# A change to a kernel

A Trainium2 kernel in raw Bass. Each change is traced through the code before it is run; then its result is given, and at the end why.

## The inputs

From the reference program:

~~~python
D_MODEL = 1024
BATCH = 1
SEQ = 256
DEPTH = 2
CHUNK = 64
N_MIXERS = 2
D_FF = 256 * ((8 * D_MODEL // 3 + 255) // 256)
RMS_EPS = 1e-6
L2_EPS = 1e-6
SC_WIDTH = 3
GDN_HEAD_DIM = 128
GDN_K_HEADS = D_MODEL // 128
GDN_V_HEADS = 2 * GDN_K_HEADS
GDN_KEY_DIM = GDN_K_HEADS * GDN_HEAD_DIM
GDN_VAL_DIM = GDN_V_HEADS * GDN_HEAD_DIM
GDN_CONV_WIDTH = 4
GDN_CONV_DIM = 2 * GDN_KEY_DIM + GDN_VAL_DIM
GDN_IN_DIM = GDN_CONV_DIM + GDN_VAL_DIM + 2 * GDN_V_HEADS
N_SC_LAYERS = (DEPTH + 1) // 2
N_GDN_LAYERS = DEPTH // 2
N_NORMS = 6
DEPTH_2 = 1
NSA_HEADS = 8
NSA_KV_HEADS = 2
NSA_HEAD_DIM = 64
NSA_GROUP = NSA_HEADS // NSA_KV_HEADS
NSA_WIDTH = NSA_HEADS * NSA_HEAD_DIM
CMP_BLOCK = 32
CMP_STRIDE = 16
SLC_BLOCK = 64
SLC_TOPK = 16
WINDOW = 512
Q_BLOCK = 128
FORCE_SCORE = 1e4
NEG_INF = -1e30
RWKV_HEADS = 8
RWKV_HEAD_DIM = 64
RWKV_WIDTH = RWKV_HEADS * RWKV_HEAD_DIM
DECAY_RANK = 64
ICLR_RANK = 64
VRES_RANK = 32
GATE_RANK = 128
LNX_EPS = 1e-5 * RWKV_HEAD_DIM
EPS = 1e-6
def setup_inputs(seed=0):
    out = dict(first_inputs(seed))
    for name, value in second_inputs(seed + 1).items():
        if name != "x":
            out[name + "_2"] = value
    return out
def setup_inputs(seed=0):
    import zlib
    import numpy as np
    out = dict(_drawn_inputs(seed))
    spreads = {}
    factors = {'gdn_dt_bias': 53.976,
     'gdn_norm_w': 4.634,
     'qk_gain_2': 8.0,
     'cmp_pe_2': 7.28,
     'rwkv_w_up_2': 4.495,
     'rwkv_k_k_2': 34.162,
     'rwkv_k_a_2': 3.441,
     'rwkv_ln_w_2': 3.864,
     'rwkv_ln_b_2': 23.71,
     'gdn_a_log': 8.0}
    for name, (base, spread) in spreads.items():
        noise = np.random.default_rng([zlib.crc32(name.encode()), seed]).standard_normal(out[name].shape)
        drawn = base * np.exp(spread * noise) if base else spread * noise
        out[name] = __import__('jax').numpy.asarray(drawn.astype(out[name].dtype))
    for name, factor in factors.items():
        out[name] = (out[name] * factor).astype(out[name].dtype)
    return out
~~~

## The kernel

This version passes the check below. Parts that the changes do not touch are left out, as marked.

~~~python
from contextlib import ExitStack
import numpy as np
import concourse.bass as bass
from concourse import mybir
F32 = mybir.dt.float32
F32R = mybir.dt.float32r
ALU = mybir.AluOpType
ACT = mybir.ActivationFunctionType
AX = mybir.AxisListType
P = 128
SEQ = 256
TB = SEQ // P
# ... lines 13 to 20 left out
ROWS = 2
RAWS, HIGHS = 10, 6
AHEAD = HIGHS - 1
GW = 512
def column_rows(ins):
    def rows(ap):
# ... lines 27 to 43 left out
def weight_groups(ins):
    g = []
    def halves(name, w, off, step, n, piece, k):
# ... lines 47 to 155 left out
def build(nc, ins, out, stages):
# ... lines 157 to 160 left out
    def add_tiles(gi, k0, k1):
        rows = groups[gi][4] if groups[gi][3] < GW // 4 and len(groups[gi][2]) == 1 else ROWS
# ... lines 163 to 184 left out
    with ctx:
# ... lines 186 to 206 left out
        ident = sb("ident", [P, P])
# ... lines 208 to 238 left out
        acc0, acc1, tr, aux = ([p[:, i, :] for i in range(2)] for p in pairs)
        acc = [acc0, acc1]
        banks = acc0 + acc1 + aux
# ... lines 242 to 286 left out
        class Carve:
            def __init__(self, start, size):
                self.at, self.end = start, start + size
# ... lines 290 to 300 left out
        place, earlier, count = [], [], [0] * 6
# ... lines 302 to 329 left out
        def at_acc(gi, tb):
            return banks[place[gi][tb]]
# ... lines 332 to 345 left out
        def load(sp, t):
# ... lines 347 to 357 left out
            rows = w.rearrange("(k p) c -> p k c", p=P)[:, k0:k0 + kn, :]
            for h in range(2):
                if len(cols) == 2:
                    sp.dma_start(dst[:, :, h * piece:(h + 1) * piece], rows[:, :, cols[h]:cols[h] + piece]).then_inc(landed[t % RAWS], 16)
                else:
                    ks = slice(h * kn // 2, (h + 1) * kn // 2)
                    sp.dma_start(dst[:, ks, :], rows[:, ks, cols[0]:cols[0] + n]).then_inc(landed[t % RAWS], 16)
# ... lines 365 to 388 left out
        def tile_products(pe, t, tb, xa, xb, before=None):
# ... lines 390 to 411 left out
        def products(pe, gi, xa, xb, before=None, at_=None, then=None, at2=None, then2=None):
# ... lines 413 to 419 left out
        def turned_products(pe, gi, two, then={}, second_pair=None):
            k = groups[gi][4]
            for i, t in enumerate(tiles_of[gi]):
# ... lines 423 to 426 left out
                for c in range(4):
# ... lines 428 to 430 left out
                    for kk in range(kn):
                        cols = slice(kk * GW + c * P, kk * GW + (c + 1) * P)
                        nc.tensor.matmul(o, high[t % HIGHS][:, cols], xhl[:, k0 + kk, :, :].rearrange("p two t -> p (two t)"), start=(k0 + kk == 0), stop=False)
                    for kk in range(kn):
                        cols = slice(kk * GW + c * P, kk * GW + (c + 1) * P)
# ... lines 436 to 454 left out
        def last_products(pe, gi, s, xa, xb, before=None, then={}, skip=0):
# ... lines 456 to 472 left out
        def keep_clock(pe, count, bank=aux[1]):
            for _ in range(count):
                nc.tensor.matmul(bank[:, 0:P], ident[:, :], ones[:, :], start=True, stop=True)
        def turn_x(pe, s, tb, h):
# ... lines 477 to 482 left out
            for i in range(4):
                mm = nc.tensor.transpose(tr[u % 2][:, i * P:(i + 1) * P], res[:, tb, (4 * h + i) * P:(4 * h + i + 1) * P], ident[:, :])
# ... lines 485 to 633 left out
        def transpose_prod(pe, gi, u):
# ... lines 635 to 637 left out
            for c in range(2):
                for tb in range(TB):
                    mm = nc.tensor.transpose(tr[u % 2][:, c * SEQ + tb * P:c * SEQ + (tb + 1) * P],
                                             prod[gi % 2][tb][:, c * P:(c + 1) * P], ident[:, :])
# ... lines 642 to 651 left out
        def hidden_low(dve, g, u, hhc):
            dve.wait_ge(hh_ready, hhc + g + 1)
            fh, fl = (x[:, :, :].rearrange("p c t -> p (c t)") for x in (hh, hl))
            s = slice(g * 512, (g + 1) * 512)
            nc.vector.tensor_tensor(fl[:, s], tr[u % 2][:, :], fh[:, s].bitcast(F32), ALU.subtract).then_inc(tr_free[u % 2], 1)
        FG = FC // 2
        class Ffn:
            factor, half_first = 0.5, False
            def __init__(self, name, g0, vector):
                self.name, self.g0, self.gain = name, g0, vector
                self.up, self.out = first[name + "_up"], first[name + "_down"]
                self.head = self.up
                self.n, self.norm, self.sil, self.hhc = plan["pre"], plan["post"], plan["sil"], plan["hhc"]
                self.norm_unit = plan["unit"]
                self.unit = plan["unit"] + DC // 2
                self.unscaled = plan["ffn"]
                plan["ffn"] += 1
                plan["pre"] += 1
                plan["post"] += 1
                plan["unit"] += DC // 2 + (2 if self.n else 4)
                plan["sil"] += 2
                plan["hhc"] += 1
# ... lines 674 to 679 left out
            def factors_pe(self, pe):
# ... lines 681 to 683 left out
                for tb in range(TB):
                    mm = nc.tensor.transpose(tr[u % 2][:, tb * P:(tb + 1) * P], prs[:, tb:tb + 1].broadcast_to([P, P]), ident[:, :])
# ... lines 686 to 805 left out
        class ShortConv:
            factor, half_first, unscaled = 1.0, True, None
            def __init__(self):
                self.cv, self.b, self.out = first["sc_cv"], first["sc_b"], first["sc_out"]
                self.head = self.cv
                self.n, self.norm = plan["pre"], plan["post"]
                self.norm_unit = plan["unit"]
                self.unit = plan["unit"] + DC // 2
                plan["pre"] += 1
                plan["post"] += 1
                self.sil = plan["sil"]
                plan["sil"] += 8
                plan["unit"] += DC // 2 + 4 + 4
                self.g0 = lambda c: vcol("norm_g", 2 * DC + c)
            def sp(self, sp):
                gain_sp(sp, self.norm, ins["norm_g"][0, 3, :])
            def turn_y(self, pe, v):
# ... lines 823 to 827 left out
                for c in range(2):
                    for tb in range(TB):
                        mm = nc.tensor.transpose(
                            tr[u % 2][:, c * SEQ + tb * P:c * SEQ + (tb + 1) * P],
                            prod[(self.b + g) % 2][tb][:, (2 * h + c) * P:(2 * h + c + 1) * P], ident[:, :])
# ... lines 833 to 928 left out
            def pool(self, pool, nxt):
                for u in range(4):
                    pool.wait_ge(sc_hh, u + 1)
                    nc.gpsimd.tensor_tensor(hl[:, 2 * u:2 * u + 2, :].rearrange("p c t -> p (c t)"), y_fm[u % 2],
                                            hh[:, 2 * u:2 * u + 2, :].rearrange("p c t -> p (c t)").bitcast(F32),
                                            ALU.subtract).then_inc(sc_hl, 1)
                between_pool(pool, self, nxt)
# ... lines 936 to 943 stand in the diff
                self.u_psum = sem(tag + "_u_psum")
                self.t_psum = sem(tag + "_t_psum")
                self.u_ready = sem(tag + "_u_ready")
                self.t_ready = sem(tag + "_t_ready")
            def nth(self, r, l, h, levels):
                return len(self.parts) * (r * levels + l) + h + 1
            def all_done(self, r):
                return 2 * len(self.parts) * self.levels * (r + 1)
            def second(self, m, l):
                return m.rearrange("p j (k two b) -> p j k two b", two=2, b=1 << l)[:, :, :, 1, :]
            def tiles(self, h):
                for i, j in enumerate(self.parts[h]):
                    for f in range(2):
                        yield i, j, f, slice(64 * f, 64 * f + 64), slice(64 * (i % 2), 64 * (i % 2) + 64)
            def pool(self, pool, r):
                U = self.U(r)
                nc.gpsimd.tensor_copy(U[:, :, :], eye[:, :].unsqueeze(1).broadcast_to([P, U.shape[1], 64])).then_inc(self.identity, 1)
            def turned_bank(self, h, i):
                return self.bt[h][i // 8], i % 8 * 64
            def start_pe(self, pe, r, h):
                A = self.A(r)
                for i, j, f, rows, _ in self.tiles(h):
                    bank, o = self.turned_bank(h, i)
                    mm = nc.tensor.matmul(bank[rows, o:o + 64], A[rows, j, rows], ident[rows, rows], start=True, stop=True)
                mm.then_inc(self.x_psum, 1)
# ... lines 969 to 976 stand in the diff
                pe.wait_ge(self.u_ready, 2 * self.nth(r, l - 1, h, self.levels))
                self.turn_pe(U, h).then_inc(self.t_psum, 1)
                for i, j, f, rows, turned in self.tiles(h):
                    mm = nc.tensor.matmul(self.bx[h][f][turned, i // 2 * 32:(i // 2 + 1) * 32], A[rows, j, rows], self.second(U[:, :, :], l)[rows, j], start=True, stop=True)
                mm.then_inc(self.x_psum, 1)
            def u_pe(self, pe, r, l, h):
                pe.wait_ge(self.x_ready, 2 * self.nth(r, l, h, self.levels))
                pe.wait_ge(self.t_ready, self.nth(r, l - 1, h, self.levels - 1))
                for i, j, f, rows, turned in self.tiles(h):
                    mm = nc.tensor.matmul(self.bx[h][i % 2][rows, 256 + i // 2 * 32:256 + (i // 2 + 1) * 32], self.T[turned, j // 2, f, :],
# ... lines 987 to 998 stand in the diff
                mask = lvmask[:, l, :].unsqueeze(1).broadcast_to([P, n, 32])
                dve.wait_ge(self.x_psum, self.nth(r, l, h, self.levels))
                for f in range(2):
                    nc.vector.tensor_tensor(self.X[:, f, p[0] // 2:p[0] // 2 + n, :], self.bx[h][f][:, 0:n * 32].rearrange("p (j c) -> p j c", j=n), mask,
                                            ALU.mult).then_inc(self.x_ready, 1)
            def u_dve(self, dve, r, l, h):
                p, b = self.parts[h], 1 << l
                n = len(p) // 2
                dve.wait_ge(self.u_psum, self.nth(r, l - 1, h, self.levels - 1))
                for q in range(2):
                    u = self.second(self.U(r)[:, p[0] + q:p[-1] + 1:2, :], l)
                    d = self.bx[h][q][:, 256:256 + n * 32].rearrange("p (j k b) -> p j k b", j=n, b=b)
                    nc.vector.tensor_tensor(u, u, d, ALU.subtract).then_inc(self.u_ready, 1)
            def start_dve(self, dve, r, h):
                p = self.parts[h]
                n = len(p) // 2
                dve.wait_ge(self.x_psum, self.nth(r, 0, h, self.levels))
                for q in range(2):
                    for i in range(0, len(p), 8):
                        m = min(8, len(p) - i) // 2
                        x = nc.vector.tensor_tensor(self.X[:, q, p[i] // 2:p[i] // 2 + m, :],
                                                    self.bt[h][i // 8][:, 0:m * 128].rearrange("p (j q c) -> p j q c", q=2, c=64)[:, :, q, 1:64:2],
# ... lines 1021 to 1023 left out
                dve.wait_ge(self.x_ready, 2 * self.nth(r, 0, h, self.levels))
                for q in range(2):
                    u = self.U(r)[:, p[0] + q:p[-1] + 1:2, 1:64:2]
                    nc.vector.tensor_tensor(u, u, self.X[:, q, p[0] // 2:p[0] // 2 + n, :], ALU.subtract).then_inc(self.u_ready, 1)
        class GatedDelta:
# ... lines 1029 to 1041 left out
            def __init__(self):
# ... lines 1043 to 1075 left out
                self.A = [c(f"gdn_A{i}", [8, P]) for i in range(2)]
                self.T, self.X, self.X6 = c("gdn_T", [4, 2, 64]), c("gdn_X", [2, 4, 32]), c("gdn_X6", [4, 64])
# ... lines 1078 to 1089 left out
                self.U = c("gdn_U", [8, P])
# ... lines 1091 to 1145 left out
                self.g_o_psum = sem("gdn_o_psum")
                self.g_o_half = sem("gdn_o_half")
                self.g_o_ready = sem("gdn_o_ready")
                self.g_osq_ready = sem("gdn_osq_ready")
                self.g_ored = sem("gdn_ored")
                self.g_oms = sem("gdn_oms")
                self.g_orn_ready = sem("gdn_orn_ready")
                self.g_o_normed = sem("gdn_o_normed")
# ... lines 1154 to 1160 stand in the diff
                self.g_last_t_ready = sem("gdn_last_t_ready")
                self.g_last_x_ready = sem("gdn_last_x_ready")
                self.g_U_corner = sem("gdn_U_corner")
                self.g_U_diag = sem("gdn_U_diag")
            def sp(self, sp):
                gain_sp(sp, self.norm, ins["norm_g"][1, 3, :])
            def small_sp(self, sp):
                if self.norm:
# ... lines 1169 to 1188 left out
            def turn_gates_pe(self, pe):
# ... lines 1190 to 1193 left out
                for tb in range(TB):
                    mm = nc.tensor.transpose(aux[1][:, 64 + tb * n:64 + (tb + 1) * n], self.sq[0][0:n, tb * P:(tb + 1) * P],
                                             ident[0:n, 0:n])
# ... lines 1197 to 1241 left out
            def pairs_pe(self, pe, s):
                if s < 8:
# ... lines 1244 to 1248 left out
                    for c in range(2):
                        for tb in range(TB):
                            mm = nc.tensor.transpose(tr[u % 2][:, c * SEQ + tb * P:c * SEQ + (tb + 1) * P],
                                                     prod[s // 2 % 2][tb][:, (2 * (s % 2) + c) * P:(2 * (s % 2) + c + 1) * P], ident[:, :])
                    mm.then_inc(tr_ready, 1)
                if s >= 2:
# ... lines 1255 to 1262 left out
                    for tb in range(TB):
                        for c in range(2):
                            mm = nc.tensor.transpose(self.back_bank(p)[:, tb * 256 + c * P:tb * 256 + (c + 1) * P],
                                                     self.channels(p)[:, c, tb * P:(tb + 1) * P], ident[:, :])
# ... lines 1267 to 1277 left out
            def back_act(self, act, p):
                bank = self.back_bank(p)
# ... lines 1280 to 1282 left out
                nc.scalar.activation(self.sq[p % 2][:, :], bank[:, :], ACT.Square).then_inc(self.g_sq_ready, 1)
                if p >= 4:
                    nc.scalar.activation(self.kt[:, :, 2 * (p - 4):2 * (p - 4) + 2, :], bank[:, :].rearrange("p (t c d) -> p t c d", t=TB, c=2),
# ... lines 1286 to 1301 left out
            def norms_dve(self, dve, p):
                dst, B = (self.s_qs, p) if p < 4 else (self.s_ks, p - 4)
                heads, vheads = slice(2 * B, 2 * B + 2), slice(4 * B, 4 * B + 4)
                dve.wait_ge(self.g_sq_ready, p + 1)
                nc.vector.tensor_reduce(dst[:, :, heads], self.sq[p % 2][:, :].rearrange("p (t c d) -> p t c d", t=TB, c=2), AX.X,
# ... lines 1307 to 1330 left out
            def value_in_pe(self, pe, s):
# ... lines 1332 to 1340 left out
                for c in range(2):
                    for tb in range(TB):
                        mm = nc.tensor.transpose(banks[2][:, c * SEQ + tb * P:c * SEQ + (tb + 1) * P],
                                                 prod[s // 2 % 2][tb][:, (2 * (s % 2) + c) * P:(2 * (s % 2) + c + 1) * P], ident[:, :])
                mm.then_inc(self.g_v_psum, 1)
            def value_in_act(self, act, s):
# ... lines 1347 to 1349 left out
                for c in range(2):
                    nc.scalar.activation(self.cv[s % 2][:, c * SEQ:(c + 1) * SEQ], banks[2][:, c * SEQ:(c + 1) * SEQ],
                                         ACT.Copy, scale=vcol("gdn_conv", 3 * 32 + 2 * s + c)).then_inc(self.g_tap3, 1)
            def value_taps_dve(self, dve, s):
                dve.wait_ge(self.g_tap3, 2 * s + 2)
                for k in range(1, 4):
                    for c in range(2):
# ... lines 1357 to 1359 left out
                        x = nc.vector.scalar_tensor_tensor(o, banks[2][:, c * SEQ:(c + 1) * SEQ - k],
# ... lines 1361 to 1365 left out
            def value_back_pe(self, pe, s):
                pe.wait_ge(self.g_silu, s + 1)
                for tb in range(TB):
                    for c in range(2):
                        mm = nc.tensor.transpose(banks[2][:, tb * 256 + c * P:tb * 256 + (c + 1) * P],
                                                 self.cv[s % 2][:, c * SEQ + tb * P:c * SEQ + (tb + 1) * P], ident[:, :])
                mm.then_inc(self.g_t2, 1)
            def value_back_dve(self, dve, s):
# ... lines 1374 to 1377 left out
                nc.vector.tensor_tensor(self.vb[:, :, h:h + 2, :], banks[2][:, :].rearrange("p (t c d) -> p t c d", t=TB, c=2), rn,
# ... lines 1379 to 1543 left out
            def pool(self, pool, nxt):
                self.spread_pool(pool, 0)
                self.inv.pool(pool, 0)
                self.mask_pool(pool, 0)
                self.key_root_pool(pool)
                for R in range(self.NB + 1):
                    if R + 1 < self.NB:
# ... lines 1551 to 1554 left out
                        self.inv.pool(pool, R + 1)
# ... lines 1556 to 1610 left out
            def inverse_pe(self, pe, B, i):
                if i == 0:
# ... lines 1613 to 1617 left out
                    self.inv.start_pe(pe, B, 0)
                elif i < 11:
                    (self.inv.x_pe if i % 2 else self.inv.u_pe)(pe, B, (i + 1) // 2, 0)
# ... lines 1621 to 1624 left out
            def inverse_act(self, act, B, i):
                if i < 11 and i % 2:
                    self.inv.t_act(act, B, (i + 1) // 2, 0)
# ... lines 1628 to 1630 left out
            def inverse_dve(self, dve, B, i):
                if i == 0:
                    self.inv.start_dve(dve, B, 0)
                elif i < 11:
                    (self.inv.x_dve if i % 2 else self.inv.u_dve)(dve, B, (i + 1) // 2, 0)
# ... lines 1636 to 1766 left out
            def decay_act(self, act, B):
                act.wait_ge(self.g_D_psum, 2 * B + 1)
                for a in range(2):
                    nc.scalar.activation(self.A[B % 2][:, 4 * a:4 * a + 4, :].rearrange("p j s -> p (j s)"), tr[a][:, :], ACT.Exp).then_inc(self.g_D_ready, 1)
            def decay_turned_pe(self, pe, B):
                pe.wait_ge(self.g_D_ready, 2 * B + 2)
                for a in range(2):
                    for j in range(4):
                        mm = nc.tensor.transpose(tr[a][:, j * P:(j + 1) * P], self.A[B % 2][:, 4 * a + j, :], ident[:, :])
# ... lines 1776 to 1785 left out
            def grams_pe(self, pe, B):
                pe.wait_ge(self.g_DT_ready, 2 * B + 2)
                pe.wait_ge(self.g_silu, 5 + B)
                for a in range(2):
                    for tb in range(TB):
                        kf = self.kf[:, 2 * B + a, tb * P:(tb + 1) * P]
                        qf = self.qf[:, 2 * B + a, tb * P:(tb + 1) * P]
                        c = slice((2 * a + tb) * P, (2 * a + tb + 1) * P)
# ... lines 1794 to 1796 left out
            def grams_dve(self, dve, B):
# ... lines 1798 to 1800 left out
                for j in range(8):
                    a, v, tb = j // 4, j // 2 % 2, j % 2
                    A = self.A[B % 2][:, j, :]
                    nc.vector.scalar_tensor_tensor(
                        A, tr[0][:, (2 * a + tb) * P:(2 * a + tb + 1) * P], self.s_br2[:, tb, 4 * B + 2 * a + v:4 * B + 2 * a + v + 1],
                        A, ALU.mult, ALU.mult).then_inc(self.g_A_ready, 1)
# ... lines 1807 to 1813 left out
            def last_x_pe(self, pe, B):
                lo, hi = slice(0, 64), slice(64, 128)
                A, Uc = self.A[B % 2], self.Uc[B % 2]
                pe.wait_ge(self.inv.u_ready, self.inv.all_done(B))
                self.inv.turn_pe(Uc, 0).then_inc(self.g_last_t, 1)
                for j in range(8):
                    turned = slice(64 * (j % 2), 64 * (j % 2) + 64)
                    mm = nc.tensor.matmul(aux[1][turned, j // 2 * 64:(j // 2 + 1) * 64], A[hi, j, lo], Uc[hi, j, :], start=True, stop=True)
                mm.then_inc(self.g_last_x, 1)
            def last_u_pe(self, pe, B):
                pe.wait_ge(self.g_last_t_ready, B + 1)
                pe.wait_ge(self.g_last_x_ready, B + 1)
                for j in range(8):
                    turned = slice(64 * (j % 2), 64 * (j % 2) + 64)
                    mm = nc.tensor.matmul((aux[1], banks[3])[j % 2][0:64, 256 + j // 2 * 64:256 + (j // 2 + 1) * 64], self.T[turned, j // 2, 0, :],
                                          self.X6[turned, j // 2, :], start=True, stop=True)
# ... lines 1830 to 1836 stand in the diff
            def last_u_dve(self, dve, B):
                dve.wait_ge(self.g_last_u, B + 1)
                dve.wait_ge(self.g_U_diag, 2 * B + 2)
                for q in range(2):
                    nc.vector.tensor_scalar(self.U[0:64, q:8:2, 64:128], (aux[1], banks[3])[q][0:64, 256:512].rearrange("p (j c) -> p j c", c=64),
                                            -1.0, None, ALU.mult).then_inc(self.g_U_corner, 1)
            def last_diag_act(self, act, B):
                if B:
                    act.wait_ge(self.g_v1_psum, B)
                act.wait_ge(self.inv.u_ready, self.inv.all_done(B))
                for f in range(2):
                    nc.scalar.activation(self.U[:, :, 64 * f:64 * f + 64], self.Uc[B % 2][:, :, :], ACT.Copy,
                                         scale=lohi[:, f:f + 1]).then_inc(self.g_U_diag, 1)
            def values0_pe(self, pe, B):
# ... lines 1851 to 1859 left out
                for v in range(4):
                    mm = nc.tensor.matmul(tr[0][:, v * P:(v + 1) * P], self.U[:, 2 * v, :], self.vb[:, 0, 4 * B + v, :], start=True, stop=True)
# ... lines 1862 to 1904 left out
            def values1_pe(self, pe, B):
                pe.wait_ge(self.g_r_ready, 4 * B + 4)
                for v in range(4):
                    mm = nc.tensor.matmul(tr[0][:, v * P:(v + 1) * P], self.U[:, 2 * v + 1, :], self.vt[:, v, :], start=True, stop=True)
# ... lines 1909 to 1935 left out
            def mean_dve(self, dve, B):
                heads = slice(4 * B, 4 * B + 4)
                for tb in range(TB):
                    dve.wait_ge(self.g_osq_ready, 2 * B + tb + 1)
                    dve.wait_ge(self.g_qe_ready, 1)
                    nc.vector.tensor_reduce(self.oss[:, tb, heads], self.vn[:, tb], AX.X, ALU.add).then_inc(self.g_ored, 1)
# ... lines 1942 to 1944 left out
            def root_pool(self, pool, B):
                heads = slice(4 * B, 4 * B + 4)
# ... lines 1947 to 1961 left out
            def turn_pe(self, pe, B, h):
# ... lines 1963 to 1966 left out
                for c in range(2):
                    for tb in range(TB):
                        mm = nc.tensor.transpose(tr[u % 2][:, c * SEQ + tb * P:c * SEQ + (tb + 1) * P],
                                                 self.vb[:, tb, 4 * B + 2 * h + c, :], ident[:, :])
# ... lines 1971 to 1983 left out
        class Steps:
            def __init__(self, name, order):
                self.sem, self.order, self.n = sem(name), order, 0
                self.at = {x: i + 1 for i, x in enumerate(order)}
# ... lines 1988 to 1993 left out
        class Mixer:
# ... lines 1995 to 1997 left out
            def __init__(self):
# ... lines 1999 to 2037 left out
                self.bt, self.kt, self.vt = (c(f"rw_{x}t", [TB, 512]) for x in "bkv")
# ... lines 2039 to 2059 left out
                self.nm, self.sm, self.inv_, self.coef = (c("mix_" + x, [2, 4]) for x in ("nm", "sum", "inv", "coef"))
# ... lines 2061 to 2066 left out
                self.A = slab_("rw_A", [16, P], 0)
# ... lines 2068 to 2070 left out
                self.X = at("rw_X", [P, 2, 8, 32], arena_at + 12 * K)
                self.U = at("rw_U", [P, 16, ND], gate_at)
                self.T = slab_("rw_T", [8, 2, ND], 40)
# ... lines 2074 to 2076 left out
                self.RM = at("rw_RM", [P, NH, ND], gain_at)
                self.M = at("rw_M", [P, 4, ND], gain_at + 2 * K)
                self.y = slab_("rw_y", [TB, NH, ND], 0)
                self.ysq = slab_("rw_ysq", [TB, NH, ND], 36)
                self.yf = slab_("rw_yf", [4, SEQ], 28)
                self.onh = slab_("mix_onh", [4, SEQ], 20, F32R)
                self.onl = slab_("mix_onl", [4, SEQ], 24, F32R)
                self.orh = slab_("mix_orh", [4, SEQ], 4, F32R)
# ... lines 2085 to 2091 stand in the diff
                if self.post:
                    sp.wait_ge(res_ready, 4 * (self.post - 1))
                for c in range(2):
                    for a in range(2):
                        sp.dma_start(self.w1[64 * a:64 * a + 64, c], ins["cmp_w1_2"][0, c].rearrange("(l two) d e -> two d l e", two=2)[a]).then_inc(self.w1_in, 16)
            def small_sp(self, sp):
                if self.post:
                    sp.wait_ge(res_ready, 4 * self.post)
# ... lines 2100 to 2107 left out
            def turn(self, pe, u, src):
                free_unit(pe, u)
                for c in range(2):
                    for tb in range(TB):
                        mm = nc.tensor.transpose(tr[u % 2][:, c * SEQ + tb * P:c * SEQ + (tb + 1) * P], src(c, tb), ident[:, :])
# ... lines 2113 to 2117 left out
            def turn_z(self, pe):
                self.bank_done(pe, self.kv)
                for c in range(2):
                    u = self.uc + c
                    free_unit(pe, u)
                    for g in range(2):
                        for tb in range(TB):
                            src = prod[self.kv % 2][tb][:, c * P + 64 * g:c * P + 64 * g + 64]
                            o = g * SEQ + tb * P
                            nc.tensor.matmul(tr[u % 2][0:64, o:o + P], src, ident[:, :], start=True, stop=True)
                            if tb == 0:
                                mm = nc.tensor.matmul(tr[u % 2][64:128, o:o + P - 1], src, ident[:, 1:P], start=True, stop=True)
                            else:
                                mm = nc.tensor.matmul(tr[u % 2][64:128, o - 1:o + P - 1], src, ident[:, :], start=True, stop=True)
# ... lines 2132 to 2316 left out
            def heads_norm(self, dve, name, sq, at_, n, f, eps):
                nc.vector.tensor_reduce(self.nst[:, :, at_:at_ + n], sq.rearrange("p t (h d) -> p t h d", d=ND),
                                                    AX.X, ALU.add).then_inc(self.DV.sem, self.DV.one(name + "red"))
# ... lines 2320 to 2322 left out
            def dve(self, dve, nxt):
# ... lines 2324 to 2336 left out
                for a in range(2):
                    r = slice(64 * a, 64 * a + 64)
# ... lines 2339 to 2393 left out
                def y_low(u):
                    v = self.uy + u
                    dve.wait_ge(AC.sem, AC.at["y_high", u])
                    s_ = slice(2 * u, 2 * u + 2)
# ... lines 2398 to 2449 left out
            def nsa_pe(self, pe):
# ... lines 2451 to 2478 left out
                for tb in range(TB):
                    for c in range(4):
                        o = (tb * 4 + c) * 16
                        for g in range(2):
                            r = slice(64 * g, 64 * g + 64)
# ... lines 2484 to 2487 left out
                for u in range(8):
# ... lines 2489 to 2499 left out
                    for g in range(2):
                        s_, bank = self.S[u % 2][g], (tr[0], aux[1])[g]
                        if u < 2:
                            nc.tensor.transpose(bank[:, 3 * P:4 * P], self.cs[:, u, 4 * g:4 * g + 4, :].rearrange("p h n -> p (h n)"), ident[:, :])
                        for k in range(3):
                            mm = nc.tensor.transpose(bank[:, k * P:(k + 1) * P], s_[:, k * P:(k + 1) * P], ident[:, :])
# ... lines 2506 to 2509 left out
            def values_pe(self, pe, c):
# ... lines 2511 to 2517 left out
                for tb in range(TB):
                    o = (c % 2) * SEQ + tb * P
                    n = 2 * tb + 3
                    for i in range(n):
                        for g in range(2):
                            r = slice(64 * g, 64 * g + 64)
# ... lines 2524 to 2530 left out
            def scores_pe(self, pe, u):
# ... lines 2532 to 2537 left out
                for tb in range(TB):
                    for g in range(2):
                        r = slice(64 * g, 64 * g + 64)
# ... lines 2541 to 2552 left out
            def nsa_act(self, act):
# ... lines 2554 to 2577 left out
                for u in range(8):
# ... lines 2579 to 2590 left out
                    for g in range(2):
                        bank = (tr[0], aux[1])[g]
                        if u < 2:
                            nc.scalar.activation(self.PTc[u][:, g * P:(g + 1) * P], bank[:, 3 * P:4 * P], ACT.Copy).then_inc(AC.sem, AC.one(("PTc", u, g)))
                        nc.scalar.activation(self.PT[u % 2][g][:, :], bank[:, 0:384], ACT.Copy).then_inc(AC.sem, AC.one(("PT", u) if g else ("PTb", u)))
# ... lines 2596 to 2603 left out
            def masked(self, dve, u):
# ... lines 2605 to 2611 left out
                for b in range(2):
                    s_ = self.S[u % 2][b]
                    dve.wait_ge(DV.sem, DV.at["sm", u, b])
                    for tb in range(TB):
                        i = 2 * b + tb
                        nc.vector.tensor_reduce(self.nm[:, u % 2, i:i + 1], s_[:, 0:P] if tb == 0 else s_[:, P:3 * P], AX.X, ALU.max,
                                                       negate=True).then_inc(DV.sem, DV.one(("nm", u, b, tb)))
            def nsa_dve(self, dve):
# ... lines 2620 to 2638 left out
                nc.vector.tensor_reduce(self.cm[:, :, :], cs, AX.X, ALU.max).then_inc(DV.sem, DV.one("cmax"))
# ... lines 2640 to 2643 left out
                nc.vector.tensor_reduce(self.csum[:, :, :], cs, AX.X, ALU.add).then_inc(DV.sem, DV.one("csum"))
# ... lines 2645 to 2668 left out
            def weights_dve(self, dve, u):
# ... lines 2670 to 2672 left out
                nc.vector.reciprocal(self.inv_[:, u % 2, :], self.sm[:, u % 2, :]).then_inc(DV.sem, DV.one(("inv", u)))
                dve.wait_ge(DV.sem, DV.at["inv", u])
# ... lines 2675 to 2690 left out
            def side_turn(self, pe, i, h):
                gi, ch = self.rw[i]
                self.bank_done(pe, gi)
                for c in range(2):
                    for tb in range(TB):
                        mm = nc.tensor.transpose(tr[1][:, c * SEQ + tb * P:c * SEQ + (tb + 1) * P],
                                                 prod[gi % 2][tb][:, (2 * h + c) * P:(2 * h + c + 1) * P], ident[:, :])
                mm.then_inc(self.PE.sem, self.PE.one(("turned", ch + 2 * h)))
            def side_pe(self, pe):
# ... lines 2700 to 2704 left out
                for i in range(2):
                    r = slice(64 * i, 64 * i + 64)
# ... lines 2707 to 2740 left out
                for h in range(2):
# ... lines 2742 to 2746 left out
                    for p in (2 * h, 2 * h + 1):
                        for tb in range(TB):
                            mm = nc.tensor.matmul(tr[1][:, (p % 2) * SEQ + tb * P:(p % 2) * SEQ + (tb + 1) * P],
                                                  self.tmp[2][:, :, :].rearrange("p a t -> p (a t)")[:, (tb * 4 + p) * P:(tb * 4 + p + 1) * P],
                                                  ident[:, :], start=True, stop=True)
# ... lines 2752 to 2886 left out
            def rwkv_pe(self, pe):
# ... lines 2888 to 2917 left out
                self.gram_pe(self.al, self.be, acc[1], 0).then_inc(PE.sem, PE.one(("A", 0)))
                pe.wait_ge(AC.sem, AC.at["tm", 0, 1])
                pe.wait_ge(AC.sem, AC.at["tm", 2, 1])
                self.gram_pe(self.al, self.be, tr, 1).then_inc(PE.sem, PE.one(("A", 1)))
                yield
                for i in range(11):
                    if i == 0:
                        pe.wait_ge(AC.sem, AC.at["A", 0, 1])
                        pe.wait_ge(DV.sem, DV.at["A", 1, 1])
# ... lines 2927 to 2932 left out
                    elif i == 2:
                        pe.wait_ge(DV.sem, DV.at["G1", 1, 1])
                        for c in range(4):
                            tb, hf = c // 2, c % 2
                            rows = slice(64 * hf, 64 * hf + 64)
# ... lines 2938 to 2958 left out
                pe.wait_ge(self.inv.u_ready, self.inv.all_done(0))
                pe.wait_ge(DV.sem, DV.at["RB", 1, 1])
                for c in range(4):
                    tb, hf = c // 2, c % 2
                    rows = slice(64 * hf, 64 * hf + 64)
                    tt = slice(64 * c, 64 * c + 64)
# ... lines 2965 to 3008 left out
            def rwkv_act(self, act):
# ... lines 3010 to 3020 left out
                act.wait_ge(PE.sem, PE.at["A", 0])
                for hp in range(2):
                    nc.scalar.activation(self.part(self.A, 0, hp), acc[1][hp][:, :].rearrange("p (q t s) -> p q t s", q=2, t=2),
                                         ACT.Copy).then_inc(AC.sem, AC.one(("A", 0, hp)))
# ... lines 3025 to 3041 left out
                for c in range(4):
                    hf = c % 2
                    rows = slice(64 * hf, 64 * hf + 64)
# ... lines 3045 to 3094 left out
            def rwkv_dve(self, dve):
# ... lines 3096 to 3106 left out
                dve.wait_ge(PE.sem, PE.at["A", 1])
                for hp in range(2):
                    nc.vector.tensor_copy(self.part(self.A, 1, hp), tr[hp][:, :].rearrange("p (q t s) -> p q t s", q=2, t=2)).then_inc(DV.sem, DV.one(("A", 1, hp)))
# ... lines 3110 to 3125 left out
                for c in range(4):
                    tb, hf = c // 2, c % 2
                    rows = slice(64 * hf, 64 * hf + 64)
                    if c:
                        dve.wait_ge(PE.sem, PE.at["aM", c])
                        for hp in range(2):
                            nc.vector.tensor_tensor(self.N1[rows, hp:8:2, :], tr[hp][rows, 0:4 * ND].rearrange("p (q d) -> p q d", q=4),
                                                    self.gv[rows, tb, hp:8:2, :], ALU.add).then_inc(DV.sem, DV.one(("N1", c) if hp else ("N1", c, 0)))
# ... lines 3134 to 3143 left out
                    nc.vector.tensor_scalar(self.SA[rows].rearrange("p h d -> p (h d)"), acc[1][0][rows, :], -1.0, None, ALU.mult).then_inc(DV.sem, DV.one(("SA", c)))
# ... lines 3145 to 3192 left out
            def mean_dve(self, dve, tb):
                DV, mean = self.DV, self.ln[:, tb, 0:8]
                dve.wait_ge(DV.sem, DV.at["yb", tb])
                nc.vector.tensor_reduce(mean, self.y[:, tb], AX.X, ALU.add).then_inc(DV.sem, DV.one(("ysum", tb)))
# ... lines 3197 to 3202 left out
            def var_dve(self, dve, tb):
                DV, var = self.DV, self.ln[:, tb, 8:16]
                dve.wait_ge(self.AC.sem, self.AC.at["ysq", tb])
                nc.vector.tensor_reduce(var, self.ysq[:, tb], AX.X, ALU.add).then_inc(DV.sem, DV.one(("ysqs", tb)))
# ... lines 3207 to 3234 left out
        class ConvFfn:
            norm, half_first = None, False
            def __init__(self):
                self.up, self.out = first["ffn2_up"], first["ffn2_down"]
                self.head = self.up
                self.n, self.post = plan["pre"], plan["post"]
                self.norm_unit = plan["unit"]
                self.unit = plan["unit"] + DC // 2
                plan["pre"] += 1
                plan["post"] += 1
                plan["unit"] += DC // 2 + 2 * FG
                self.g0 = lambda c: vcol("norm_ffn", c)
                self.tap2, self.tap1, self.half, self.silu_done, self.y_done, self.high_done, self.low_done = (
                    sem("ffn2_" + x) for x in ("tap2", "tap1", "half", "silu", "y", "high", "low"))
                c = Carve(arena_at, 10 * 4096)
                self.conv = [[c(f"ffn2_conv{i}{h}", [2, SEQ]) for h in range(2)] for i in range(2)]
                self.y = [c(f"ffn2_y{i}", [2 * SEQ]) for i in range(2)]
# ... lines 3252 to 3373 left out
        def rows_start(eng, b, sem_):
            r = 0
            for _, rows, n in vec_rows[b]:
                for c in range(P // rows.shape[1]):
                    eng.dma_start(stage_rows[b][r:r + n, c * rows.shape[1]:(c + 1) * rows.shape[1]], rows).then_inc(sem_, 16)
# ... lines 3379 to 3431 left out
        def _(pool):
            pool.memset(ident[:, :], 0.0).then_inc(ident_zero, 1)
# ... lines 3434 to 3444 left out
            pool.tensor_tensor(eye[:, :], ident[:, 0:64], ident[:, 64:128], ALU.add).then_inc(consts, 1)
# ... lines 3446 to 3530 left out
~~~

## The check

Each version is built for the chip and then run in the instruction-level simulator with its race detector on. The run must end, and the outputs must be finite and agree with the reference within bounds. A version can fail by a data race, a semaphore race, a deadlock, NaN or inf, wrong values, a read of memory that it has not written, or a refusal by the build. The simulator fills memory that was never written with NaN and refuses most reads of bytes that still belong to an earlier tile.

## Change 1, to the kernel above

~~~diff
--- before.py
+++ after.py
@@ -936,8 +936,8 @@
         def g1(i, n):
             return lambda c: vcol("norm_g", (6 * i + n) * DC + c)
         class Inverse:
-            def __init__(self, tag, parts, levels, A, U, T, X, bt, bx):
-                self.parts, self.levels, self.A, self.U, self.T, self.X, self.bt, self.bx = parts, levels, A, U, T, X, bt, bx
+            def __init__(self, tag, parts, levels, A, U, T, X, bt, bx, tt):
+                self.parts, self.levels, self.A, self.U, self.T, self.X, self.bt, self.bx, self.tt = parts, levels, A, U, T, X, bt, bx, tt
                 self.identity = sem(tag + "_identity")
                 self.x_psum = sem(tag + "_x_psum")
                 self.x_ready = sem(tag + "_x_ready")
@@ -969,8 +969,11 @@
             def turn_pe(self, U, h):
                 p = self.parts[h]
                 for i in range(0, len(p), 2):
-                    bank, o = self.turned_bank(h, i)
-                    mm = nc.tensor.transpose(bank[:, o:o + 128], U[:, p[i]:p[i] + 2, :].rearrange("p j c -> p (j c)"), ident[:, :])
+                    for f in range(2):
+                        rows = slice(64 * f, 64 * f + 64)
+                        bank, o = self.tt[h][f]
+                        mm = nc.tensor.transpose(bank[:, o + 32 * i:o + 32 * i + 64], U[rows, p[i]:p[i] + 2, :].rearrange("p j c -> p (j c)"),
+                                                 ident[rows, rows])
                 return mm
             def x_pe(self, pe, r, l, h):
                 A, U = self.A(r), self.U(r)
@@ -987,12 +990,15 @@
                                           self.X[turned, f, j // 2, :], start=True, stop=True)
                 mm.then_inc(self.u_psum, 1)
             def t_act(self, act, r, l, h):
+                act.wait_ge(self.t_psum, self.nth(r, l - 1, h, self.levels - 1))
+                self.turned_act(act, h).then_inc(self.t_ready, 1)
+            def turned_act(self, act, h):
                 p = self.parts[h]
-                act.wait_ge(self.t_psum, self.nth(r, l - 1, h, self.levels - 1))
-                for i in range(0, len(p), 8):
-                    n = min(8, len(p) - i)
-                    x = nc.scalar.activation(self.T[:, p[i] // 2:(p[i] + n) // 2].rearrange("p j f c -> p (j f c)"), self.bt[h][i // 8][:, 0:n * 64], ACT.Copy)
-                x.then_inc(self.t_ready, 1)
+                n = len(p) // 2
+                for f in range(2):
+                    bank, o = self.tt[h][f]
+                    x = nc.scalar.activation(self.T[:, p[0] // 2:p[0] // 2 + n, f, :], bank[:, o:o + 64 * n].rearrange("p (j c) -> p j c", c=64), ACT.Copy)
+                return x
             def x_dve(self, dve, r, l, h):
                 p = self.parts[h]
                 n = len(p) // 2
@@ -1154,7 +1160,7 @@
                 self.g_o_gated = sem("gdn_o_gated")
                 self.g_zhh = sem("gdn_zhh")
                 self.inv = Inverse("gdn_inv", (range(8),), 6, lambda r: self.A[r % 2], lambda r: self.Uc[r % 2], self.T, self.X,
-                                   ((aux[0],),), ((aux[1], banks[3]),))
+                                   ((aux[0],),), ((aux[1], banks[3]),), (((aux[0], 0), (banks[3], 256)),))
                 self.g_last_t = sem("gdn_last_t")
                 self.g_last_x = sem("gdn_last_x")
                 self.g_last_u = sem("gdn_last_u")
@@ -1830,7 +1836,7 @@
                 mm.then_inc(self.g_last_u, 1)
             def last_act(self, act, B):
                 act.wait_ge(self.g_last_t, B + 1)
-                nc.scalar.activation(self.T[:, :].rearrange("p j f c -> p (j f c)"), aux[0][:, :], ACT.Copy).then_inc(self.g_last_t_ready, 1)
+                self.inv.turned_act(act, 0).then_inc(self.g_last_t_ready, 1)
             def last_x_dve(self, dve, B):
                 dve.wait_ge(self.g_last_x, B + 1)
                 nc.vector.tensor_copy(self.X6[:, :, :].rearrange("p j c -> p (j c)"), aux[1][:, 0:256]).then_inc(self.g_last_x_ready, 1)
@@ -2085,7 +2091,7 @@
                 self.orl = slab_("mix_orl", [4, SEQ], 32, F32R)
                 self.yh = slab_("mix_yh", [8, SEQ], 8, F32R)
                 self.yl = slab_("mix_yl", [8, SEQ], 16, F32R)
-                self.inv = Inverse("rw_inv", (range(16),), 6, lambda r: self.A, lambda r: self.U, self.T, self.X, (aux,), (tr,))
+                self.inv = Inverse("rw_inv", (range(16),), 6, lambda r: self.A, lambda r: self.U, self.T, self.X, (aux,), (tr,), (((aux[0], 0), (aux[1], 0)),))
             def sp(self, sp):
                 pass
             def w1_sp(self, sp):
~~~

### Trace

1. The hunks, in order.
- `Inverse.__init__`: new argument `tt`, per part h and half f a pair (PSUM bank, column offset).
- `turn_pe`: one 128×128 transpose into `bt` becomes two transposes per pair, input `U[rows, ...]` on 64 partitions, output `bank[:, o+32i : o+32i+64]` of `tt[h][f]`, identity `ident[rows, rows]`.
- `t_act` and new `turned_act`: two ScalarE copies, one per f, from `tt[h][f]` into `T[:, ..., f, :]`; the increment sits on the last.
- GDN `Inverse`: `tt` is `aux[0]` at 0 for f=0 and `banks[3]` at 256 for f=1; `bx` stays `(aux[1], banks[3])`.
- `last_act`: calls `turned_act`, increments `g_last_t_ready` once.
- RWKV `Inverse`: `tt` is `aux[0]` and `aux[1]`, both at 0; `bx` is `tr`.

2. Bank names. `banks = acc0 + acc1 + aux`, so `banks[3]` is `acc1[1]`, and `banks[4:6]` are `aux`. In GDN, `bx[0][1]` and `tt[0][1]` are the same bank. In RWKV, `tt` uses `aux` and `bx` uses `tr`, which are four different banks.

3. Values of the new transposes. Input: partitions 64f..64f+63, free (j c) of 128. Output: 128 partitions (j c) × 64 columns, each column being partition 64f+col of U. The old output had column p = 64f+col at offset `i % 8 * 64`, and the flat copy `p (j f c)` made `T[:, i/2, f, col]` equal column 64f+col of pair i/2. The new copy gives `T[:, jj, f, c] = bank[o + 64jj + c]`, and pair i=2jj is written at `o + 32*i = o + 64jj`. The contents of T agree with the old ones.

4. Extents. GDN: len(p)=8, i=0,2,4,6, n=4. f=0 writes `aux[0]` columns 0:64, 64:128, 128:192, 192:256. f=1 writes `banks[3]` 256:320 up to 448:512, the end of the 512-column bank. `turned_act` reads 0:256 and 256:512, all written. RWKV: i=0..14, last write 448:512, n=8, read 0:512 of each bank; T is [8, 2, ND], index 0:8. All accesses are in bounds and written first.

5. Legality. Input and identity both start at partition 64f, so the row tile position matches the operands; the output starts at PSUM partition 0. The two row tiles, f=0 and f=1, write different banks in both instances. This meets the rule of the Trainium skill, "PSUM — Partial Sum Buffer", that different row tiles may not access one bank at once. Neighbours on PE: in `x_pe` the row tile f=1 matmuls write `bx[h][1]`, `banks[3]`, the same row tile as the f=1 transposes. The f=0 matmuls write `aux[1]`, which no GDN transpose touches. ScalarE reads fp32 from PSUM and writes SBUF, which is legal.

6. Semaphore counts. `t_psum` still gets one increment per `x_pe`, on the last transpose of its `turn_pe`; matmuls complete in program order, so it covers all eight. `t_ready` got one increment on the last copy and still does. For RWKV the old code already had two copies with one increment. For GDN the f=0 copy now carries none; the waits `nth(r, l-1, h, levels-1)` keep their values: r=0, l=1 gives 1; l=5 gives 5; r=1, l=1 gives 6. No wait was removed.

7. Do the transposes overwrite data in `banks[3]` 256:512 still being read? `u_pe` writes `bx[h][1][rows, 256 + i//2*32 ...]`, columns 256:384, and `u_dve` with q=1 reads them. `x_pe` at level l begins with `pe.wait_ge(self.u_ready, 2 * nth(r, l-1, h, levels))`: r=0, l=1 waits for 2 (the two increments of `start_dve`), l=2 for 4, l=5 for 10. Both `u_dve` reads of the earlier level are counted there, so that wait closes it. In the other direction `u_pe` waits on `t_ready`, so it overwrites 256:384 only after the ScalarE read.

8. Does PE write `banks[3]` while ScalarE reads it? GDN, r=0, l=1:
- `self.turn_pe(U, h).then_inc(self.t_psum, 1)` brings `t_psum` to 1.
- `t_act`: `act.wait_ge(self.t_psum, 1)` passes; the f=1 copy reads `banks[3][:, 256:512]` on all 128 partitions.
- PE goes on with no wait: `nc.tensor.matmul(self.bx[h][f][turned, i // 2 * 32:...]` with f=1 writes `banks[3]` columns 0:32 (i=0, partitions 0:64; i=1, partitions 64:128), up to 96:128 (i=6, 7).
No line between these matmuls and the ScalarE read orders them: `x_pe` never waits on `t_ready`, and `t_act` never waits on `x_psum`. The columns are disjoint, but the same skill page states that two engines on one bank × quadrant collide whether or not the bytes are the same. The read spans all four quadrants. Before the change `t_act` read `aux[0]` only, and `x_pe` wrote `aux[1]` and `banks[3]`, so no bank was shared. The conflict is new.

9. A second pair on that bank. `x_dve` waits only `dve.wait_ge(self.x_psum, nth(r, l, h, levels))`, which is 2 for l=1, and then reads `self.bx[h][1][:, 0:128]`. `t_act` may be reading `banks[3][:, 256:512]` at that time, and nothing printed orders VectorE against ScalarE here. Read against read by two engines in one bank also collides. Both pairs recur at l=1..5 for every B. The callers of `inverse_pe`, `inverse_act` and `inverse_dve` are partly left out; the bodies of `x_pe`, `t_act` and `x_dve` are printed whole, and a wait in a caller cannot fall between `turn_pe` and the matmuls of one `x_pe`.

10. The last step. `last_x_pe` waits `all_done(B)` = 12(B+1), then transposes into `aux[0]` 0:256 and `banks[3]` 256:512. Its matmuls write `aux[1]` only, and `last_x_dve` reads `aux[1]`, so `last_act` meets neither. `last_u_pe` waits `g_last_t_ready` before writing `banks[3][0:64, 256:512]`. The earlier reader of those bytes, `last_u_dve` of B-1, is new as a hazard for the first `turn_pe` of B; the waits of `inverse_pe` at i == 0 are left out, and nothing is concluded from them.

11. RWKV. `turn_pe` writes `aux[0]` and `aux[1]`, which `start_dve` read; the wait on `u_ready` ≥ 2 follows `start_dve`'s own wait on `x_ready`, so those reads are done. At later levels the earlier `t_act` read is covered by `u_pe` waiting on `t_ready` ahead of the next `x_pe`. The `x_pe` matmuls and `x_dve` use `tr`, a bank ScalarE does not read here. This instance is ordered.

12. Weighing. Values, extents, counts and operands hold, so a refusal by the build, a deadlock or a read of unwritten memory is not expected. The fault met first is step 8: in the first GDN inverse at level 1, the ScalarE copy out of `banks[3]` 256:512 and the PE matmuls into `banks[3]` 0:128 are unordered on every schedule. Step 9 follows directly. The remaining doubt is whether the detector tracks PSUM by bank rather than by bytes; the check names bank conflicts among data races. The run is expected to fail with a PSUM bank conflict.

Verdict before the run: it fails with a data race (chance of passing: 9 in 100).

### Result

The version failed with a data race.

~~~text
PsumBankConflict: PSUM bank conflict (core 0): Activation READ(acc1) and the earlier PE WRITE(acc1) both use PSUM bank 3, partitions 0-31, and nothing orders them: the earlier instruction is PE instruction #3827 and engine Activation is only synchronized with PE instructions through #3817.
Prior Instruction I-12616 :  PE Matmult out=[dt.float32@acc1_set+576:[[1024, 64], [1, 32]]] in=[dt.float32@gdn_Uc0_95_set+33026:[[512, 64], [4, 16], [1, 2]], dt.float32@gdn_A0_90_set+66112:[[1024, 64], [1, 64]]] start_tensor_calc=True stop_tensor_calc=True tile_size=(64, 64) tile_position=(64, 0) 
Current Instruction I-3559 : ACT Activation out=[dt.float32@gdn_T_92_set+64:[[512, 128], [128, 4], [1, 64]]] in=[dt.float32@acc1_set+768:[[1024, 128], [1, 256]], 0, 1, 0] func=ActivationFunctionType.Copy  update:S[gdn_inv_t_ready]++1
~~~

## Trying a fix

Steps 8 and 9 found it: acc1_set+576 is column 64 of `banks[3]`, written by PE #3827, the matmul for i=4, f=1; Activation reads from +768, column 256, synchronized only through #3817, the last transpose. Both row tiles need `aux[0]`, and therefore an order between them.

~~~diff
--- before.py
+++ after.py
@@ -967,17 +967,19 @@
                     mm = nc.tensor.matmul(bank[rows, o:o + 64], A[rows, j, rows], ident[rows, rows], start=True, stop=True)
                 mm.then_inc(self.x_psum, 1)
-            def turn_pe(self, U, h):
+            def turn_pe(self, pe, U, h, done, n):
                 p = self.parts[h]
-                for i in range(0, len(p), 2):
-                    for f in range(2):
-                        rows = slice(64 * f, 64 * f + 64)
-                        bank, o = self.tt[h][f]
+                for f in range(2):
+                    rows = slice(64 * f, 64 * f + 64)
+                    bank, o = self.tt[h][f]
+                    if f:
+                        pe.wait_ge(done, 2 * n - 1)
+                    for i in range(0, len(p), 2):
                         mm = nc.tensor.transpose(bank[:, o + 32 * i:o + 32 * i + 64], U[rows, p[i]:p[i] + 2, :].rearrange("p j c -> p (j c)"),
                                                  ident[rows, rows])
-                return mm
+                    mm.then_inc(done, 1)
             def x_pe(self, pe, r, l, h):
                 A, U = self.A(r), self.U(r)
                 pe.wait_ge(self.u_ready, 2 * self.nth(r, l - 1, h, self.levels))
-                self.turn_pe(U, h).then_inc(self.t_psum, 1)
+                self.turn_pe(pe, U, h, self.t_psum, self.nth(r, l - 1, h, self.levels - 1))
                 for i, j, f, rows, turned in self.tiles(h):
                     mm = nc.tensor.matmul(self.bx[h][f][turned, i // 2 * 32:(i // 2 + 1) * 32], A[rows, j, rows], self.second(U[:, :, :], l)[rows, j], start=True, stop=True)
@@ -991,5 +993,5 @@
                 mm.then_inc(self.u_psum, 1)
             def t_act(self, act, r, l, h):
-                act.wait_ge(self.t_psum, self.nth(r, l - 1, h, self.levels - 1))
+                act.wait_ge(self.t_psum, 2 * self.nth(r, l - 1, h, self.levels - 1))
                 self.turned_act(act, h).then_inc(self.t_ready, 1)
             def turned_act(self, act, h):
@@ -1161,5 +1163,5 @@
                 self.g_zhh = sem("gdn_zhh")
                 self.inv = Inverse("gdn_inv", (range(8),), 6, lambda r: self.A[r % 2], lambda r: self.Uc[r % 2], self.T, self.X,
-                                   ((aux[0],),), ((aux[1], banks[3]),), (((aux[0], 0), (banks[3], 256)),))
+                                   ((aux[0],),), ((aux[1], banks[3]),), (((aux[0], 0), (aux[0], 256)),))
                 self.g_last_t = sem("gdn_last_t")
                 self.g_last_x = sem("gdn_last_x")
@@ -1822,5 +1824,5 @@
                 A, Uc = self.A[B % 2], self.Uc[B % 2]
                 pe.wait_ge(self.inv.u_ready, self.inv.all_done(B))
-                self.inv.turn_pe(Uc, 0).then_inc(self.g_last_t, 1)
+                self.inv.turn_pe(pe, Uc, 0, self.g_last_t, B + 1)
                 for j in range(8):
                     turned = slice(64 * (j % 2), 64 * (j % 2) + 64)
@@ -1836,5 +1838,5 @@
                 mm.then_inc(self.g_last_u, 1)
             def last_act(self, act, B):
-                act.wait_ge(self.g_last_t, B + 1)
+                act.wait_ge(self.g_last_t, 2 * B + 2)
                 self.inv.turned_act(act, 0).then_inc(self.g_last_t_ready, 1)
             def last_x_dve(self, dve, B):
~~~

ScalarE again reads only `aux[0]`, while `x_pe` writes `aux[1]` and `banks[3]`. The f=1 transposes wait for the f=0 increment, which PE issued earlier, so no other engine can block that wait. Counts double: 1 and 2 at the first level, 9 and 10 at the fifth, and `last_act` waits for 2B+2. A left-out caller of `turn_pe`, or a left-out wait on these semaphores, is the main risk. A pass is likely. Chance of passing: 85 in 100.

The patched version passed the check.

The run confirms the cure in the simulator; the patched version was not run on a chip. GDN gives up its separate bank for f=1, and its row tiles now go in turn. "Both row tiles need `aux[0]`" overstates: a `t_ready` wait in `x_pe` before the f=1 matmuls would also order the pair. RWKV's rows already use two banks, so its wait is more order than needed. Both pairs of counts hold for r=0 only. Step 8 alone found the reported pair; step 9 names another. "ScalarE again reads only `aux[0]`, while `x_pe` writes `aux[1]` and `banks[3]`" holds for GDN's copies and matmuls: the transposes of `x_pe` still write `aux[0]`, and `t_psum` orders them before the copies, while RWKV's copies read `aux[1]` too.

## Why change 1 failed

The rule, in the message and in the Trainium skill, "PSUM — Partial Sum Buffer", is that two engines must be ordered per bank × quadrant, not per address. Before the change GDN's `t_act` read only `bt`, `aux[0]`, which the `bx` matmuls never write. A chip would be harmed whenever the accesses overlap in time: that page reports `PSUM_COLLISION`, status 1004, and mostly wrong data for the reader.

The trace in hindsight. The forecast of a bank conflict was right, and step 8 decided it.

Step 5 is false in one clause: "`aux[1]`, which no GDN transpose touches". `turn_gates_pe` transposes into `aux[1][:, 64 + tb * n:...]`; the claim does hold for GDN's `Inverse.turn_pe`. The verdict did not depend on it. Step 6's "all eight" is GDN's count; `turn_pe` of RWKV issues sixteen transposes, and the increment on the last covers them in the same way.

Step 8's "no bank was shared" counts only the `bx` matmuls: the transposes of `x_pe` wrote `aux[0]`, the bank `t_act` read, and `t_psum` ordered those.

The message settles the doubt of step 12: for two engines in PSUM the detector does not go by bytes, since it reports disjoint columns as a conflict by bank and partition group. Step 12's clause that "the check names bank conflicts among data races" is false: the printed check names a data race and says nothing of banks.

Step 9's ScalarE/VectorE pair was not reported and was not run separately; the patched version removes it by taking the copy off `banks[3]`. Step 10's `last_u_dve` hazard is not new by bank: in the kernel that passed, the first `x_pe` of B already wrote `banks[3]`, with no wait between its `turn_pe` and those matmuls. In the patched version those transposes no longer write that bank.

To carry over. When a change moves a PSUM output into spare columns of a bank already in use, list, for the new write and for its reader, every access by another engine to that bank × quadrant, and find the wait that orders each pair. Disjoint columns do not separate two engines.
